# A change to a kernel

A Trainium2 kernel in raw Bass. Each change is traced through the code before it is run; then its result is given, and at the end why.

## The inputs

From the reference program:

~~~python
D_MODEL = 1024
BATCH = 1
SEQ = 256
DEPTH = 2
D_FF = 2816
MLA_HEADS = 4
MLA_Q_LORA = 384
MLA_KV_LORA = 256
MLA_NOPE = 128
MLA_ROPE = 64
MLA_V = 128
MLA_W = MLA_HEADS * MLA_V
MLSTM_HEADS = 4
MLSTM_DH = 128
MLSTM_W = MLSTM_HEADS * MLSTM_DH
MLSTM_CONV = 4
RET_HEADS = 4
RET_DH = 128
RET_W = RET_HEADS * RET_DH
N_BRANCH = 3
Q_BLOCK = 128
CHUNK = 128
ROPE_THETA = 10000.0
NORM_EPS = 1e-5
NEG_INF = -1e30
DN_ALPHA = (2 * DEPTH) ** 0.25
DN_BETA = (8 * DEPTH) ** -0.25
IN_SPLITS = (MLA_Q_LORA, MLA_KV_LORA, MLA_ROPE,
             MLSTM_W, MLSTM_W, MLSTM_W,
             MLSTM_HEADS, MLSTM_HEADS, MLSTM_W,
             RET_W, RET_W, RET_W, RET_W,
             N_BRANCH * D_MODEL)
IN_COLS = sum(IN_SPLITS)
kernel_name = 'hybrid_mla_mlstm_retention_macaron_deepnorm'
~~~

The reference program's inputs, by name, type and shape:

~~~text
x: float32 [1, 256, 1024]
positions: int32 [1, 256]
ffn1_w_gate: float32 [2, 1024, 2816]
ffn1_w_up: float32 [2, 1024, 2816]
ffn1_w_down: float32 [2, 2816, 1024]
ln1_g: float32 [2, 1024]
ln1_b: float32 [2, 1024]
w_in: float32 [2, 1024, 7880]
mla_q_norm_g: float32 [2, 384]
mla_w_uq: float32 [2, 384, 768]
mla_kv_norm_g: float32 [2, 256]
mla_w_ukv: float32 [2, 256, 1024]
mlstm_conv_w: float32 [2, 4, 1024]
mlstm_conv_b: float32 [2, 1024]
mlstm_gate_b: float32 [2, 8]
mlstm_norm_g: float32 [2, 512]
ret_norm_g: float32 [2, 512]
w_br_mla: float32 [2, 512, 1024]
w_br_mlstm: float32 [2, 512, 1024]
w_br_ret: float32 [2, 512, 1024]
gate_b: float32 [2, 3, 1024]
w_out: float32 [2, 1024, 1024]
ln2_g: float32 [2, 1024]
ln2_b: float32 [2, 1024]
ffn2_w_gate: float32 [2, 1024, 2816]
ffn2_w_up: float32 [2, 1024, 2816]
ffn2_w_down: float32 [2, 2816, 1024]
ln3_g: float32 [2, 1024]
ln3_b: float32 [2, 1024]
~~~

## The kernel

This version passes the check below. Parts that the changes do not touch are left out, as marked.

~~~python
from contextlib import ExitStack
import concourse.bass as bass
import numpy as np
from concourse import mybir
F32 = mybir.dt.float32
F32R = mybir.dt.float32r
I32 = mybir.dt.int32
ALU = mybir.AluOpType
ACT = mybir.ActivationFunctionType
AX = mybir.AxisListType
P = 128
DEPTH, SEQ, D_MODEL, D_FF = 2, 256, 1024, 2816
TT = SEQ // P
KC = D_MODEL // P
HEADS, DH = 4, 128
ROPE = 64
Q_LORA, KV_LORA = 384, 256
QC, VC = Q_LORA // P, KV_LORA // P
CONV = 4
EPS = 1e-5
ALPHA = (2 * DEPTH) ** 0.25
MLA_SCALE = (DH + ROPE) ** -0.5
HEAD_SCALE = DH ** -0.5
NEG = -1e30
THETA = 10000.0
FB = 256
NF = D_FF // FB
UNIT = 2048
RING = 3
U_FFN = 3 * NF
MIX_FIXED, MIX_LOOP, MIX_OUT = 23, 18, 4
U_MIX = MIX_FIXED + MIX_LOOP + MIX_OUT
U_LAYER = 2 * U_FFN + U_MIX
FFN_BASE = (0, U_FFN + U_MIX)
MIX_BASE = U_FFN
assert U_LAYER % RING == 0 and U_FFN % RING == 0 and U_MIX % RING == 0
C_MQ, C_MV, C_GATES, C_MO = 704, 1728, 2240, 2248
C_RQ, C_RK, C_RV, C_RG, C_GL = 2760, 3272, 3784, 4296, 4808
PARAM_SIZES = dict(ln_g=24, ln_b=24, q_g=QC, kv_g=VC, conv_w=CONV * 8, conv_b=8, ml_g=4, rt_g=4,
                   gate_b=24, i_b=1, f_b=1)
PARAM_AT, NPAR = {}, 0
# ... lines 42 to 44 left out
CONST_SIZES = dict(ident=P, ones=P, mask=384, pmask=384, decay=HEADS * 384, sel=HEADS * P,
                   invf=2, sign=2, eps=2, one=1)
CONST_AT, NCONST = {}, 0
# ... lines 48 to 50 left out
TWO_PI = 2 * np.pi
PI_A = float(np.float32(6.28125))
PI_B = float(np.float32(np.round((TWO_PI - PI_A) * 2 ** 19) / 2 ** 19))
PI_C = float(np.float32(TWO_PI - PI_A - PI_B))
PI_MAX = 3.1415925
ANGLE_STEPS = 12
ROUND = 1.5 * 2.0 ** 23
def constants():
# ... lines 59 to 62 left out
    c[:, at["ones"]:at["ones"] + P] = 1.0
    lower = np.where(i[None, :] <= i[:, None], 0.0, NEG)
    c[:, at["mask"]:at["mask"] + 128] = lower
    c[:, at["mask"] + 256:at["mask"] + 384] = lower
    upper = np.where(i[None, :] >= i[:, None], 0.0, -NEG)
    c[:, at["pmask"]:at["pmask"] + 128] = upper
    c[:, at["pmask"] + 256:at["pmask"] + 384] = upper
    for h in range(HEADS):
        lg = np.log(1.0 - 2.0 ** (-5.0 - h))
        d = (i[None, :] - i[:, None]).astype(np.float64)
        o = at["decay"] + 384 * h
        c[:, o:o + 128] = c[:, o + 256:o + 384] = np.where(d >= 0, np.exp(lg * d), 0.0)
        c[:, o + 128:o + 256] = np.exp(lg * (d + 128))
        c[h, at["sel"] + h * P:at["sel"] + (h + 1) * P] = 1.0
    for n, half in enumerate((DH // 2, ROPE // 2)):
        c[:, at["invf"] + n] = np.float32(THETA) ** (-(i % half).astype(np.float32) / np.float32(half))
        c[:, at["sign"] + n] = np.where(i % (2 * half) < half, -1.0, 1.0)
# ... lines 80 to 83 left out
def build(nc, a):
    ctx = ExitStack()
    at = [nc.sbuf_base + 31 & ~31]
    def place(name, shape, dt, offset):
        return nc.alloc_sbuf_tensor_at(name, shape, dt, offset=offset)
    def sb(name, shape, dt=F32):
        t = place(name, shape, dt, at[0])
        at[0] += 4 * int(np.prod(shape[1:])) + 31 & ~31
        return t
    def region(nbytes):
        start = at[0]
        at[0] += nbytes
        return start
    def sem(name):
        return ctx.enter_context(nc.semaphore(name))
    cst = sb("cst", [P, NCONST])
    par_all = sb("par_all", [P, DEPTH, NPAR])
    par = sb("par", [P, NPAR])
    angles = sb("angles", [P, 4, SEQ])
    tables = sb("tables", [P, 4, SEQ])
    cos_r, sin_r, cos_m, sin_m = (tables[:, n, :] for n in range(4))
    raw = sb("raw", [P, RING, UNIT])
    whi, wlo = sb("whi", [P, RING, UNIT], F32R), sb("wlo", [P, RING, UNIT], F32R)
    xhi, xlo = sb("xhi", [P, KC, SEQ], F32R), sb("xlo", [P, KC, SEQ], F32R)
    xtok = sb("xtok", [P, TT, D_MODEL])
    stats = sb("stats", [P, TT, 2, 6])
    mv = sb("mv", [P, TT, 2])
    std = sb("std", [P, TT])
    rstd = sb("rstd", [P, TT])
    shift = sb("shift", [P, 1])
    mx = sb("mx", [P, HEADS, 2])
    rowsum = sb("rowsum", [P, HEADS, 2])
    rinv = sb("rinv", [P, HEADS, 2])
    a_col = sb("a_col", [P, TT, HEADS])
    pause, warm = sb("pause", [P, 1]), sb("warm", [P, 1])
    r_u2, r_rows, r_y, r_b = region(24576), region(5120), region(24576), region(15360)
    r_qk, r_mv, r_rq, r_rk = region(8192), region(4096), region(4096), region(4096)
    assert at[0] <= nc.sbuf_top, (at[0], nc.sbuf_top)
    silu = place("silu", [P, 2 * SEQ], F32, r_u2)
# ... lines 123 to 128 left out
    hlo_last = place("hlo_last", [P, 2 * SEQ], F32R, r_u2 + 10240)
    g_row = place("g_row", [P, D_MODEL], F32, r_u2 + 16384)
    b_row = place("b_row", [P, D_MODEL], F32, r_u2 + 20480)
    PADW = SEQ + CONV - 1
    conv_in = place("conv_in", [P, 8, PADW], F32, r_u2)
    rv = place("rv", [P, TT, HEADS * DH], F32, r_u2)
    rg = place("rg", [P, HEADS, SEQ], F32, r_u2 + 4096)
    rot = place("rot", [P, 2 * SEQ], F32, r_u2 + 8320)
    rot_sw = place("rot_sw", [P, 2 * SEQ], F32, r_u2 + 10368)
    bc = place("bc", [P, 2, 2 * SEQ], F32, r_u2 + 12416)
    sc = place("sc", [P, 2, 384], F32, r_u2 + 16512)
    pt = place("pt", [P, 2, 384], F32, r_u2 + 19584)
    row_i = place("row_i", [HEADS, SEQ], F32, r_rows)
    row_f = place("row_f", [HEADS, SEQ], F32, r_rows + 1024)
    row_t = place("row_t", [HEADS, SEQ], F32, r_rows + 2048)
    row_m = place("row_m", [HEADS, 2 * SEQ], F32, r_rows + 3072)
    lat = place("lat", [P, QC + VC, SEQ], F32, r_y)
    lat_sq = place("lat_sq", [P, QC + VC, SEQ], F32, r_y + 5120)
    lhi = place("lhi", [P, QC + VC, SEQ], F32R, r_y + 10240)
    llo = place("llo", [P, QC + VC, SEQ], F32R, r_y + 15360)
    yhi = place("yhi", [P, 3, HEADS, SEQ], F32R, r_y)
    ylo = place("ylo", [P, 3, HEADS, SEQ], F32R, r_y + 12288)
    mhi = place("mhi", [P, KC, SEQ], F32R, r_y)
    mlo = place("mlo", [P, KC, SEQ], F32R, r_y + 12288)
    k_rope = place("k_rope", [P, SEQ], F32, r_b)
    q_nope = place("q_nope", [P, HEADS, SEQ], F32, r_b + 1024)
    q_rope = place("q_rope", [P, 2, SEQ], F32, r_b + 5120)
    k_nope = place("k_nope", [P, HEADS, SEQ], F32, r_b + 7168)
    v_mla = place("v_mla", [P, TT, HEADS * DH], F32, r_b + 11264)
    ht = place("ht", [P, 2, 2 * SEQ], F32, r_b)
    ht_sq = place("ht_sq", [P, 2 * SEQ], F32, r_b + 4096)
    ht_rs = place("ht_rs", [P, 2 * SEQ], F32, r_b + 6144)
    mo = place("mo", [P, HEADS, SEQ], F32, r_b + 8192)
    lat_rs = place("lat_rs", [P, 2 * SEQ], F32, r_b + 13312)
    ml_qk = place("ml_qk", [P, 8, SEQ], F32, r_qk)
    merged = place("merged", [P, KC, SEQ], F32, r_qk)
    ml_v = place("ml_v", [P, TT, HEADS * DH], F32, r_mv)
    gate = place("gate", [P, 4, SEQ], F32, r_mv)
    rq = place("rq", [P, HEADS, SEQ], F32, r_rq)
    rk = place("rk", [P, HEADS, SEQ], F32, r_rk)
    pos_i = place("pos_i", [P, SEQ], I32, r_y)
    pos_f = place("pos_f", [P, SEQ], F32, r_y + 1024)
    ang = place("ang", [P, SEQ], F32, r_y + 2048)
    turns = place("turns", [P, SEQ], F32, r_y + 3072)
    whole = place("whole", [P, SEQ], F32, r_y + 4096)
    ps = ctx.enter_context(nc.psum_tensor("ps", [P, 8, 512], F32))
    def C(name, n=None, off=0):
        o = CONST_AT[name] + off
        return cst[:, o:o + (n or CONST_SIZES[name])]
    def par_col(name, n):
        o = PARAM_AT[name] + n
        return par[:, o:o + 1]
    ident, ones = C("ident"), C("ones")
    square_loaded, const_loaded = sem("square_loaded"), sem("const_loaded")
    x_loaded, out_stored = sem("x_loaded"), sem("out_stored")
    w_loaded = [sem(f"w_loaded{s}") for s in range(RING)]
    w_hi, w_lo, w_used = sem("w_hi"), sem("w_lo"), sem("w_used")
    angle_step, sin_ready, sign_ready = sem("angle_step"), sem("sin_ready"), sem("sign_ready")
    x_turned, x_copied = sem("x_turned"), sem("x_copied")
    par_ready = sem("par_ready")
    silu_done, prod_done, hid_hi, hid_lo = sem("silu_done"), sem("prod_done"), sem("hid_hi"), sem("hid_lo")
    y_cleared = sem("y_cleared")
    rows_loaded = sem("rows_loaded")
    y_bank = sem("y_bank")
    ln_sum, ln_stats, ln_var, ln_std = sem("ln_sum"), sem("ln_stats"), sem("ln_var"), sem("ln_std")
    ln_rstd, ln_shift = sem("ln_rstd"), sem("ln_shift")
    ln_rows0, ln_rows1 = sem("ln_rows0"), sem("ln_rows1")
    ln_turned = sem("ln_turned")
    x_scaled, rows_scaled, xtok_ready = sem("x_scaled"), sem("rows_scaled"), sem("xtok_ready")
    x_hi, x_ready = sem("x_hi"), sem("x_ready")
    lat_copied, lat_squared, lat_summed = sem("lat_copied"), sem("lat_squared"), sem("lat_summed")
    lat_std, lat_rstd, lat_scaled = sem("lat_std"), sem("lat_rstd"), sem("lat_scaled")
    lat_hi, lat_lo = sem("lat_hi"), sem("lat_lo")
    rot_copied, rot_parts, rotated = sem("rot_copied"), sem("rot_parts"), sem("rotated")
    conv_pad, conv_copied, conv_tap, qk_silu = sem("conv_pad"), sem("conv_copied"), sem("conv_tap"), sem("qk_silu")
    q_copied, k_copied, v_copied = sem("q_copied"), sem("k_copied"), sem("v_copied")
# ... lines 205 to 221 left out
    def unit_no(l, k, f=0):
        return l * U_LAYER + f * RING + (k + 1)
    def loaded_no(l, k, f=0):
        return (l * (U_LAYER // RING) + f + (k // RING + 1)) * 16
    free_no = unit_no
    def done_no(l, k, f=0):
        return unit_no(l, k, f) + RING
    def step_no(l, w, f):
        return l * (2 * NF) + f + (w * NF + 1)
    MIX_SIZE = ([2048, 2048, KC * 192] + [2048] * 4 + [QC * 384] * 2 + [VC * 1024] + [2048] * 2
                + [KC * 2 * HEADS] + [2048] * (MIX_FIXED - 13 + MIX_LOOP + MIX_OUT))
    def size_of(k):
        return MIX_SIZE[k - MIX_BASE] if MIX_BASE <= k < MIX_BASE + U_MIX else UNIT
    def flat(ap):
        return ap.rearrange("p a b -> p (a b)")
    def halves(ap):
        return ap.rearrange("p (a b) -> p a b", a=2)
    def twice(table):
        return table.unsqueeze(1).broadcast_to([P, 2, SEQ])
    PROJ = ["c0", "c1", "c2", "qk0", "qk1", "qk2", "qk3", "qn0", "qr", "qn1", "kn0", "kn1", "v0", "v1",
            "mv0", "mv1", "gates", "rq0", "rq1", "rk0", "rk1", "rv0", "rv1", "mo0", "mo1", "rg0", "rg1"]
    SMALL = ["rms", "S0", "S1", "T0", "T1", "pv0", "S2", "S3", "aT", "T2", "T3", "bc0", "bc1", "pv1",
# ... lines 244 to 246 left out
    BANK = {n: 4 + i % 4 for i, n in enumerate(PROJ)} | {n: i % 4 for i, n in enumerate(SMALL)}
    block = ctx.enter_context(nc.Block())
    @block.sync
    def _(sp):
# ... lines 251 to 256 left out
        def load(l, k, src, shape, f=0):
            n = int(np.prod(shape))
            sp.wait_ge(w_lo, free_no(l, k, f))
            sp.dma_start(raw[:, k % RING, 0:n].rearrange("p (a b) -> p a b", a=shape[0]), src)\
              .then_inc(w_loaded[k % RING], 16)
        def chunks(src):
            return src.rearrange("(k p) n -> p k n", p=P)
        def load_in(l, m, lo, n):
            load(l, MIX_BASE + m, chunks(a["w_in"][l, :, lo:lo + n]), (KC, n))
        def load_rows(l, w):
            sp.wait_ge(xtok_ready, l * 6 + (2 * w + 1))
            if w == 1:
                sp.wait_ge(rt_summed, l * 2 + 2)
            for i, dst in enumerate((g_row, b_row)):
                sp.dma_start(dst[:, :], a["ln_rows"][l, w, i, :].partition_broadcast(P)).then_inc(rows_loaded, 16)
        def ffn(l, w):
            base = FFN_BASE[w]
            wg, wu, wd = (a[f"ffn{w + 1}_w_{n}"] for n in ("gate", "up", "down"))
            def cols(src, f):
                return chunks(src[l, :, bass.ds(f * FB, FB)])
            def rows(f):
                return chunks(wd[l, bass.ds(f * FB, FB), :])
# ... lines 279 to 306 left out
                             chunks(a["w_in"][l, :, bass.ds(b * D_MODEL + start, 256)]), (KC, 256), b * 2)
                    load(l, MIX_BASE + 25 + 3 * h, chunks(a["w_br"][l, b, :, 512 * h:512 * h + 512]),
                         (HEADS, 512), b * 2)
            load_rows(l, 1)
            for i in range(MIX_OUT):
                load(l, MIX_BASE + 41 + i, chunks(a["w_out"][l, 256 * i:256 * i + 256, :]), (2, D_MODEL))
        with sp.Fori(0, DEPTH) as l:
            ffn(l, 0)
            mixer(l)
            ffn(l, 1)
        sp.wait_ge(xtok_ready, DEPTH * 6 + 1)
        sp.dma_start(a["out"].rearrange("b (t p) d -> p (b t) d", p=P), xtok[:, :, :]).then_inc(out_stored, 16)
        sp.wait_ge(out_stored, 16)
    @block.gpsimd
    def _(pool):
        pool.wait_ge(w_loaded[RING - 1], 16)
        pool.dma_start(cst[:, 2 * P:], a["consts"][:, 2 * P:]).then_inc(const_loaded, 16)
        pool.dma_start(pos_i[:, :], a["positions"][0, :].partition_broadcast(P)).then_inc(const_loaded, 16)
        pool.dma_start(par_all[:, :, :], a["params"].rearrange("l p n -> p l n")).then_inc(const_loaded, 16)
        pool.wait_ge(const_loaded, 48)
        pool.tensor_copy(pos_f[:, :], pos_i[:, :]).then_inc(angle_step, 1)
        for n in range(4):
            quarter = 0.25 if n % 2 == 0 else 0.0
            s0 = ANGLE_STEPS * n + 1
            pool.wait_ge(angle_step, s0)
            pool.tensor_scalar(ang[:, :], pos_f[:, :], C("invf", 1, n // 2), None, ALU.mult).then_inc(angle_step, 1)
            pool.wait_ge(angle_step, s0 + 1)
            pool.tensor_scalar(turns[:, :], ang[:, :], 1 / TWO_PI, quarter, ALU.mult, ALU.add).then_inc(angle_step, 1)
            pool.wait_ge(angle_step, s0 + 2)
            pool.tensor_scalar(turns[:, :], turns[:, :], ROUND, None, ALU.add).then_inc(angle_step, 1)
            pool.wait_ge(angle_step, s0 + 3)
            pool.tensor_scalar(turns[:, :], turns[:, :], ROUND, None, ALU.subtract).then_inc(angle_step, 1)
            for i, part in enumerate((PI_A, PI_B, PI_C)):
                pool.wait_ge(angle_step, s0 + 4 + 2 * i)
                pool.tensor_scalar(whole[:, :], turns[:, :], part, None, ALU.mult).then_inc(angle_step, 1)
                pool.wait_ge(angle_step, s0 + 5 + 2 * i)
                pool.tensor_tensor(ang[:, :], ang[:, :], whole[:, :], ALU.subtract).then_inc(angle_step, 1)
            pool.wait_ge(angle_step, s0 + 10)
            pool.tensor_scalar(ang[:, :], ang[:, :], quarter * TWO_PI, None, ALU.add).then_inc(angle_step, 1)
            pool.wait_ge(angle_step, s0 + 11)
            pool.tensor_scalar(angles[:, n, :], ang[:, :], PI_MAX, -PI_MAX, ALU.min, ALU.max).then_inc(angle_step, 1)
        pool.wait_ge(angle_step, 4 * ANGLE_STEPS + 1)
        for n in (1, 3):
            pool.tensor_scalar(angles[:, n, :], angles[:, n, :], C("sign", 1, n // 2), None,
                               ALU.mult).then_inc(sign_ready, 1)
        with pool.Fori(0, DEPTH) as l:
            for w in range(3):
                pool.wait_ge(rows_loaded, l * 96 + 32 * (w + 1))
                for t in range(TT):
                    pool.wait_ge(ln_rows1 if t else ln_rows0, l * 6 + (2 * w + 2))
                    pool.tensor_tensor(xtok[:, t, :], z[:, t, :], g_row[:, :], ALU.mult).then_inc(rows_scaled, 1)
                for t in range(TT):
                    pool.wait_ge(rows_scaled, l * 6 + (2 * w + t + 1))
                    pool.tensor_tensor(xtok[:, t, :], xtok[:, t, :], b_row[:, :], ALU.add).then_inc(xtok_ready, 1)
    @block.scalar
    def _(act):
        def hi(l, k, f=0):
            n = size_of(k)
            act.wait_ge(w_loaded[k % RING], loaded_no(l, k, f))
            act.wait_ge(w_used, free_no(l, k, f))
            act.activation(whi[:, k % RING, 0:n], raw[:, k % RING, 0:n], ACT.Copy).then_inc(w_hi, 1)
# ... lines 368 to 373 left out
            def silu_of(j, k, f):
                act.wait_ge(w_used, done_no(l, k, f))
                act.wait_ge(prod_done, step_no(l, w, j))
                act.activation(silu[:, :], ps[:, 4, :], ACT.Silu).then_inc(silu_done, 1)
# ... lines 378 to 388 left out
        def layer_norm(l, w, early):
# ... lines 390 to 393 left out
            def root(t):
                act.wait_ge(ln_var, l * 6 + (2 * w + t + 1))
                act.activation(std[:, t:t + 1], mv[:, t, 1:2], ACT.Sqrt,
                               bias=C("eps", 1, 0 if w == 1 else 1)).then_inc(ln_std, 1)
            def half_rows(c):
                part = slice(512 * c, 512 * c + 512)
                act.activation(z[:, 0, part], z[:, 0, part], ACT.Identity, bias=shift[:, :],
                               scale=rstd[:, 0:1]).then_inc(ln_rows0, 1)
# ... lines 402 to 414 left out
        def mixer(l):
            m0 = MIX_BASE
            def copy(dst, job, lo=0, n=512, func=ACT.Copy, src=slice(0, P)):
                return act.activation(dst, ps[src, BANK[job], lo:lo + n], func)
            def swap(job, half):
                copy(rot[:, :], job)
                for p0 in range(0, P, half):
                    p1 = p0 ^ half
                    last = copy(rot_sw[p0:p0 + half, :], job, src=slice(p1, p1 + half))
                return last
            def exps(h):
                act.wait_ge(s_negmax, l * 4 + (h + 1))
                for q, (c0, c1) in enumerate(((0, P), (P, 3 * P))):
                    last = act.activation(sc[:, h % 2, c0:c1], sc[:, h % 2, c0:c1], ACT.Exp,
                                          bias=mx[:, h, q:q + 1], accum_out=rowsum[:, h, q:q + 1])
                last.then_inc(s_exp, 1)
            def pt_copy(h):
                act.wait_ge(p_turned, l * 4 + (h + 1))
                copy(pt[:, h % 2, :], f"T{h}", 0, 384).then_inc(p_copied, 1)
            def bc_copy(h):
                act.wait_ge(bc_done, l * 4 + (h + 1))
                copy(bc[:, h % 2, :], f"bc{h}").then_inc(bc_copied, 1)
            def decay(h):
                act.wait_ge(decay_arg, l * 4 + (h + 1))
                act.activation(sc[:, h % 2, :], sc[:, h % 2, :], ACT.Exp, scale=-1.0).then_inc(decay_ready, 1)
            def norm_std(n):
                act.wait_ge(h_vars, l * 4 + (n + 1))
                if n:
                    act.wait_ge(h_scaled, l * 4 + n)
                act.activation(ht_rs[:, :], ps[:, BANK[f"{'mr'[n // 2]}_var{n % 2}"], :], ACT.Sqrt,
                               scale=1.0 / DH, bias=C("eps", 1)).then_inc(h_std, 1)
            hi(l, m0 + 3)
            act.wait_ge(sign_ready, 2)
            act.activation(tables[:, :, :], angles[:, :, :], ACT.Sin).then_inc(sin_ready, 1)
            act.wait_ge(w_used, done_no(l, m0))
            copy(flat(lat[:, 0:2, :]), "c0").then_inc(lat_copied, 1)
# ... lines 451 to 475 left out
            act.wait_ge(w_used, done_no(l, m0 + 8))
            act.wait_ge(rotated, l * 6 + 1)
            swap("qr", 32).then_inc(rot_copied, 1)
            copy(flat(q_nope[:, 2:4, :]), "qn1").then_inc(q_copied, 1)
# ... lines 480 to 500 left out
            act.wait_ge(gm_row_ready, l + 1)
            act.activation(row_m[:, SEQ:], row_t[:, :], ACT.Exp, scale=-1.0).then_inc(floor_ready, 1)
            act.wait_ge(w_used, done_no(l, m0 + 13))
            act.wait_ge(rotated, l * 6 + 2)
            swap("rq0", 64).then_inc(rot_copied, 1)
            exps(2)
            exps(3)
            hi(l, m0 + 17)
            act.wait_ge(w_used, done_no(l, m0 + 14))
            act.wait_ge(rotated, l * 6 + 3)
            swap("rq1", 64).then_inc(rot_copied, 1)
            act.wait_ge(mla_done, l * 2 + 1)
# ... lines 513 to 517 left out
            act.wait_ge(w_used, done_no(l, m0 + 15))
            act.wait_ge(rotated, l * 6 + 4)
            swap("rk0", 64).then_inc(rot_copied, 1)
            decay(0)
            decay(1)
            hi(l, m0 + 19)
            act.wait_ge(w_used, done_no(l, m0 + 16))
            act.wait_ge(rotated, l * 6 + 5)
            swap("rk1", 64).then_inc(rot_copied, 1)
            hi(l, m0 + 20)
# ... lines 528 to 547 left out
            for b in range(3):
                turn = l * 3 + b
                for h in range(2):
                    for i in range(3):
# ... lines 552 to 554 left out
                        act.wait_ge(w_used, done_no(l, m0 + 23 + 6 * b + 3 * h + i))
                        act.wait_ge(branch_added, turn * 4 + (2 + i if h else 1))
                        if b == h == 0:
                            act.wait_ge(ml_summed, l * 4 + 4)
# ... lines 559 to 576 left out
    def _(dve):
        def lo(l, k, f=0):
            n = size_of(k)
            dve.wait_ge(w_hi, unit_no(l, k, f))
            dve.tensor_tensor(wlo[:, k % RING, 0:n], raw[:, k % RING, 0:n],
                              whi[:, k % RING, 0:n].bitcast(F32), ALU.subtract).then_inc(w_lo, 1)
# ... lines 583 to 590 left out
            def product(j, k, f):
                dve.wait_ge(silu_done, step_no(l, w, j))
                dve.wait_ge(w_used, done_no(l, k, f))
                dve.wait_ge(hid_lo, step_no(l, w, j))
                dve.tensor_tensor(hid[:, :], silu[:, :], ps[:, 5, :], ALU.mult).then_inc(prod_done, 1)
            def split(j, f, dst_hi=hhi, dst_lo=hlo):
                dve.wait_ge(prod_done, step_no(l, w, j) + 1)
                if f is not None:
                    dve.wait_ge(w_used, done_no(l, base + 4, f))
                dve.tensor_copy(dst_hi[:, :], hid[:, :]).then_inc(hid_hi, 1)
                dve.wait_ge(hid_hi, step_no(l, w, j))
                dve.tensor_tensor(dst_lo[:, :], hid[:, :], dst_hi[:, :].bitcast(F32),
                                  ALU.subtract).then_inc(hid_lo, 1)
# ... lines 604 to 617 left out
        def split_x(pair, stage):
            part = slice(2 * pair, 2 * pair + 2)
            dve.tensor_copy(xhi[:, part, :], xf[:, part, :]).then_inc(x_hi, 1)
            dve.wait_ge(x_hi, stage * 4 + (pair + 1))
            dve.tensor_tensor(xlo[:, part, :], xf[:, part, :], xhi[:, part, :].bitcast(F32),
                              ALU.subtract).then_inc(x_ready, 1)
        def layer_norm(l, w, early):
# ... lines 625 to 630 left out
            def add_x(b):
                t, part = b // 2, slice(512 * (b % 2), 512 * (b % 2) + 512)
                if b < 3:
                    dve.wait_ge(y_bank, turn * 3 + (b + 1))
                else:
                    dve.wait_ge(w_used, done_no(l, MIX_BASE + U_MIX - 1 if w == 1 else FFN_BASE[w // 2] + U_FFN - 1))
                dve.scalar_tensor_tensor(out=z[:, t, part], in0=xtok[:, t, part], scalar=coef, in1=ps[:, b, :],
                                         op0=ALU.mult, op1=ALU.add).then_inc(ln_sum, 1)
            def measure(b):
                dve.wait_ge(ln_sum, turn * 4 + (b + 1))
                dve.bn_stats(stats[:, b // 2, b % 2, :], z[:, b // 2, 512 * (b % 2):512 * (b % 2) + 512])\
                   .then_inc(ln_stats, 1)
            def aggregate(t):
                dve.bn_aggr(mv[:, t, :], flat(stats[:, t, :, :])).then_inc(ln_var, 1)
            def invert(t):
                dve.wait_ge(ln_std, turn * 2 + (t + 1))
                dve.reciprocal(rstd[:, t:t + 1], std[:, t:t + 1]).then_inc(ln_rstd, 1)
                dve.wait_ge(ln_rstd, turn * 2 + (t + 1))
# ... lines 649 to 665 left out
            for c in range(2):
                part = slice(512 * c, 512 * c + 512)
                dve.tensor_scalar(z[:, 1, part], z[:, 1, part], mv[:, 1, 0:1], rstd[:, 1:2],
                                  ALU.subtract, ALU.mult).then_inc(ln_rows1, 1)
# ... lines 670 to 674 left out
            for k in early[2:]:
                lo(l, k)
        def mixer(l):
            m0 = MIX_BASE
            def stt(out, in0, scalar, op0, in1, op1):
                return dve.scalar_tensor_tensor(out=out, in0=in0, scalar=scalar, in1=in1, op0=op0, op1=op1)
            def rotate(r, dst, cos, sin, n=2):
                def wide(x):
                    return halves(x[:, :]) if n == 2 else x[:, 0:SEQ]
                factors = [twice(t) if n == 2 else t for t in (cos, sin)]
                dve.wait_ge(sin_ready, l + 1)
                dve.wait_ge(rot_copied, l * 6 + (r + 1))
                dve.tensor_tensor(wide(rot), wide(rot), factors[0], ALU.mult)
                dve.tensor_tensor(wide(rot_sw), wide(rot_sw), factors[1], ALU.mult).then_inc(rot_parts, 1)
                dve.wait_ge(rot_parts, l * 6 + (r + 1))
                dve.tensor_tensor(dst, wide(rot), wide(rot_sw), ALU.add).then_inc(rotated, 1)
            def conv(i):
                dve.wait_ge(conv_copied, l * 4 + (i + 1))
                dve.wait_ge(conv_pad, l + 1)
                for n, tap in enumerate(range(CONV - 1, -1, -1)):
                    for c, j in enumerate((2 * i, 2 * i + 1)):
                        col = par_col("conv_w", 8 * tap + j)
                        shifted = conv_in[:, j, tap:tap + SEQ]
                        if n == 0:
                            dve.tensor_scalar(ml_qk[:, j, :], shifted, col, par_col("conv_b", j),
                                              ALU.mult, ALU.add).then_inc(conv_tap, 1)
                        else:
                            dve.wait_ge(conv_tap, l * 32 + (8 * i + 2 * (n - 1) + c + 1))
                            stt(ml_qk[:, j, :], shifted, col, ALU.mult, ml_qk[:, j, :], ALU.add).then_inc(conv_tap, 1)
            def scores(h):
                dve.wait_ge(s_done, l * 4 + (h + 1))
                if h >= 2:
                    dve.wait_ge(p_turned, l * 4 + (h - 1))
                stt(sc[:, h % 2, :], ps[:, BANK[f"S{h}"], 0:384], MLA_SCALE, ALU.mult, C("mask"),
                    ALU.add).then_inc(s_masked, 1)
                dve.wait_ge(s_masked, l * 4 + (h + 1))
                for q, (c0, c1) in enumerate(((0, P), (P, 3 * P))):
                    last = dve.tensor_reduce(mx[:, h, q:q + 1], sc[:, h % 2, c0:c1], AX.X, ALU.max)
                last.then_inc(s_max, 1)
                dve.wait_ge(s_max, l * 4 + (h + 1))
                dve.tensor_scalar(mx[:, h, :], mx[:, h, :], -1.0, None, ALU.mult).then_inc(s_negmax, 1)
            def probs(h):
                dve.wait_ge(s_exp, l * 4 + (h + 1))
                dve.reciprocal(rinv[:, h, :], rowsum[:, h, :]).then_inc(s_rsum, 1)
                dve.wait_ge(s_rsum, l * 4 + (h + 1))
                for q, (c0, c1) in enumerate(((0, P), (P, 3 * P))):
                    last = dve.tensor_scalar(sc[:, h % 2, c0:c1], sc[:, h % 2, c0:c1], rinv[:, h, q:q + 1],
                                             None, ALU.mult)
                last.then_inc(s_probs, 1)
            def split_y(n, src):
                hi_p, lo_p = (flat(t[:, n // 2, 2 * (n % 2):2 * (n % 2) + 2, :]) for t in (yhi, ylo))
                dve.tensor_copy(hi_p, src).then_inc(y_hi, 1)
                dve.wait_ge(y_hi, l * 6 + (n + 1))
                dve.tensor_tensor(lo_p, src, hi_p.bitcast(F32), ALU.subtract).then_inc(y_lo, 1)
            def y_mla(p):
                dve.wait_ge(mla_done, l * 2 + (p + 1))
                split_y(p, ps[:, BANK[f"pv{p}"], :])
            def args(h):
                dve.wait_ge(bc_copied, l * 4 + (h + 1))
                dve.wait_ge(a_copied, l + 1)
                if h < 2:
                    dve.wait_ge(p_turned, l * 4 + (h + 3))
                else:
                    dve.wait_ge(ml_summed, l * 4 + (h - 1))
                stt(sc[:, h % 2, 0:SEQ], bc[:, h % 2, 0:SEQ], a_col[:, 0, h:h + 1], ALU.subtract,
                    C("pmask", SEQ), ALU.add)
                stt(sc[:, h % 2, SEQ:384], bc[:, h % 2, P:SEQ], a_col[:, 1, h:h + 1], ALU.subtract,
                    C("pmask", P, SEQ), ALU.add).then_inc(decay_arg, 1)
            def weigh(h):
                dve.wait_ge(ml_scored, l * 4 + (h + 1))
                dve.wait_ge(decay_ready, l * 4 + (h + 1))
                stt(sc[:, h % 2, :], ps[:, BANK[f"mS{h}"], 0:384], HEAD_SCALE, ALU.mult, sc[:, h % 2, :],
                    ALU.mult).then_inc(ml_probs, 1)
            def ml_out(h):
                bank = ps[:, BANK[f"mpv{h}"], :]
                floor = bc[:, h % 2, SEQ:]
                dve.wait_ge(ml_summed, l * 4 + (h + 1))
                stt(floor, bank[:, SEQ:], -1.0, ALU.mult, floor, ALU.max).then_inc(den_step, 1)
                dve.wait_ge(den_step, l * 12 + (3 * h + 1))
                dve.tensor_tensor(floor, bank[:, SEQ:], floor, ALU.max).then_inc(den_step, 1)
                dve.wait_ge(den_step, l * 12 + (3 * h + 2))
                dve.reciprocal(floor, floor).then_inc(den_step, 1)
                dve.wait_ge(den_step, l * 12 + (3 * h + 3))
                dve.tensor_tensor(ht[:, h // 2, (h % 2) * SEQ:(h % 2 + 1) * SEQ], bank[:, 0:SEQ], floor,
                                  ALU.mult).then_inc(h_ready, 1)
            def center(n):
                p = n % 2
                dve.wait_ge(h_means, l * 4 + (n + 1))
                stt(ht[:, p, :], ps[:, BANK[f"{'mr'[n // 2]}_mean{p}"], :], -1.0 / DH, ALU.mult, ht[:, p, :],
                    ALU.add).then_inc(h_centred, 1)
                dve.wait_ge(h_centred, l * 4 + (n + 1))
                if n:
                    dve.wait_ge(h_vars, l * 4 + n)
                dve.tensor_tensor(ht_sq[:, :], ht[:, p, :], ht[:, p, :], ALU.mult).then_inc(h_squared, 1)
            def normalise(n):
# ... lines 770 to 773 left out
                for i in range(2):
                    part = slice(i * SEQ, (i + 1) * SEQ)
                    last = stt(ht[:, p, part], ht[:, p, part], par_col("ml_g" if n < 2 else "rt_g", 2 * p + i),
                               ALU.mult, ht_rs[:, part], ALU.mult)
                last.then_inc(h_scaled, 1)
                dve.wait_ge(mo_ready if n < 2 else rg_ready, l * 2 + (p + 1))
                dve.wait_ge(h_scaled, l * 4 + (n + 1))
                dve.tensor_tensor(ht[:, p, :], ht[:, p, :], flat((mo if n < 2 else rg)[:, 2 * p:2 * p + 2, :]),
                                  ALU.mult).then_inc(h_gated, 1)
                dve.wait_ge(h_gated, l * 4 + (n + 1))
                split_y(n + 2, ht[:, p, :])
            def ret_probs(h):
                dve.wait_ge(rt_scored, l * 4 + (h + 1))
                if h >= 2:
                    dve.wait_ge(rt_summed, l * 2 + 1)
                stt(pt[:, h % 2, :], ps[:, BANK[f"rS{h}"], 0:384], HEAD_SCALE, ALU.mult,
                    C("decay", 384, 384 * h), ALU.mult).then_inc(rt_probs, 1)
            def ret_out(p):
                dve.wait_ge(rt_summed, l * 2 + (p + 1))
                dve.wait_ge(y_lo, l * 6 + (p + 3))
                dve.tensor_copy(ht[:, p, :], ps[:, BANK[f"rpv{p}"], :]).then_inc(rt_copied, 1)
            dve.wait_ge(xtok_ready, l * 6 + 3)
            dve.memset(conv_in[:, :, 0:CONV - 1], 0.0).then_inc(conv_pad, 1)
            lo(l, m0 + 3)
            for i in range(3):
                part = slice(2 * i, min(2 * i + 2, QC + VC))
                dve.wait_ge(lat_copied, l * 3 + (i + 1))
                dve.tensor_tensor(lat_sq[:, part, :], lat[:, part, :], lat[:, part, :],
                                  ALU.mult).then_inc(lat_squared, 1)
                if i < 2:
                    lo(l, m0 + 4 + i)
            rotate(0, k_rope[:, :], cos_m, sin_m, 1)
            lo(l, m0 + 6)
            dve.wait_ge(lat_std, l + 1)
            dve.reciprocal(lat_rs[:, :], lat_rs[:, :]).then_inc(lat_rstd, 1)
            dve.wait_ge(lat_rstd, l + 1)
            for c in range(QC + VC):
                g = par_col("q_g", c) if c < QC else par_col("kv_g", c - QC)
                last = stt(lat[:, c, :], lat[:, c, :], g, ALU.mult,
                           lat_rs[:, 0:SEQ] if c < QC else lat_rs[:, SEQ:], ALU.mult)
            last.then_inc(lat_scaled, 1)
            dve.wait_ge(lat_scaled, l + 1)
            dve.tensor_copy(lhi[:, :, :], lat[:, :, :]).then_inc(lat_hi, 1)
            dve.wait_ge(lat_hi, l + 1)
            dve.tensor_tensor(llo[:, :, :], lat[:, :, :], lhi[:, :, :].bitcast(F32), ALU.subtract).then_inc(lat_lo, 1)
            conv(0)
            lo(l, m0 + 7)
            conv(1)
            lo(l, m0 + 8)
            lo(l, m0 + 9)
            conv(2)
            lo(l, m0 + 10)
            lo(l, m0 + 11)
            rotate(1, q_rope[:, :, :], cos_m, sin_m)
            lo(l, m0 + 12)
            dve.wait_ge(w_used, done_no(l, m0 + 9))
            for t in range(TT):
                dve.tensor_copy(v_mla[:, t, :], ps[:, BANK[f"v{t}"], :]).then_inc(v_copied, 1)
            lo(l, m0 + 13)
            dve.wait_ge(w_used, done_no(l, m0 + 11))
            for t in range(TT):
                dve.tensor_copy(ml_v[:, t, :], ps[:, BANK[f"mv{t}"], :]).then_inc(v_copied, 1)
            lo(l, m0 + 14)
            scores(0)
            scores(1)
            gbank = ps[0:HEADS, BANK["gates"], :]
            dve.wait_ge(w_used, done_no(l, m0 + 12))
            dve.tensor_scalar(row_i[:, :], gbank[:, 0:SEQ], par_col("i_b", 0)[0:HEADS, :], None, ALU.add)
            dve.tensor_scalar(row_f[:, :], gbank[:, SEQ:], par_col("f_b", 0)[0:HEADS, :], None,
                              ALU.add).then_inc(f_pre, 1)
            dve.wait_ge(f_pre, l + 1)
            stt(row_t[:, :], row_f[:, :], -1.0, ALU.mult, row_f[:, :], ALU.max).then_inc(f_abs, 1)
# ... lines 846 to 849 left out
            dve.wait_ge(f_log, l + 1)
            dve.memset(row_m[:, SEQ:], 0.0)
            stt(row_f[:, :], row_f[:, :], 0.0, ALU.min, row_t[:, :], ALU.subtract).then_inc(log_f, 1)
            dve.wait_ge(log_f, l + 1)
            dve.tensor_tensor_scan(row_t[:, :], row_f[:, :], row_m[:, SEQ:], 0.0, ALU.add,
                                   ALU.add).then_inc(g_row_ready, 1)
            dve.wait_ge(g_row_ready, l + 1)
            dve.tensor_tensor(row_i[:, :], row_i[:, :], row_t[:, :], ALU.subtract).then_inc(a_row_ready, 1)
            dve.wait_ge(a_row_ready, l + 1)
            dve.tensor_tensor_scan(row_m[:, 0:SEQ], row_i[:, :], row_i[:, :], 0.0, ALU.max,
                                   ALU.max).then_inc(m_row_ready, 1)
            dve.wait_ge(m_row_ready, l + 1)
            dve.tensor_tensor(row_t[:, :], row_t[:, :], row_m[:, 0:SEQ], ALU.add).then_inc(gm_row_ready, 1)
            lo(l, m0 + 16)
            y_mla(0)
# ... lines 865 to 869 left out
            probs(3)
            rotate(2, rq[:, 0:2, :], cos_r, sin_r)
            lo(l, m0 + 17)
            rotate(3, rq[:, 2:4, :], cos_r, sin_r)
            lo(l, m0 + 18)
            args(0)
# ... lines 876 to 910 left out
            for b in range(3):
                turn = l * 3 + b
                for h in range(2):
# ... lines 914 to 922 left out
                    for c in range(2):
                        part = gate[:, 2 * c:2 * c + 2, :]
                        dst = merged[:, 4 * h + 2 * c:4 * h + 2 * c + 2, :]
                        if b == 0:
                            dve.tensor_tensor(dst, halves(ps[:, 6 + c, :]), part, ALU.mult).then_inc(branch_added, 1)
                        else:
                            dve.tensor_tensor(part, halves(ps[:, 6 + c, :]), part, ALU.mult).then_inc(gate_used, 1)
                    for c in range(2):
                        if b:
                            dst = merged[:, 4 * h + 2 * c:4 * h + 2 * c + 2, :]
                            dve.wait_ge(gate_used, l * 8 + (4 * b + 2 * h + c - 3))
                            dve.wait_ge(branch_added, turn * 4 + (2 * h + c - 2))
                            dve.tensor_tensor(dst, dst, gate[:, 2 * c:2 * c + 2, :], ALU.add).then_inc(branch_added, 1)
                    if b == 2:
                        for i in (2 * h, 2 * h + 1):
# ... lines 938 to 958 left out
    def _(pe):
        def tile3(out, w_hi_ap, w_lo_ap, x_hi_ap, x_lo_ap, start, stop):
            pe.matmul(out, w_hi_ap, x_hi_ap, start=start, stop=False)
            pe.matmul(out, w_hi_ap, x_lo_ap, start=False, stop=False)
            return pe.matmul(out, w_lo_ap, x_hi_ap, start=False, stop=stop)
        def slot(k, width):
            n = size_of(k)
            return tuple(t[:, k % RING, 0:n].rearrange("p (k n) -> p k n", n=width) for t in (whi, wlo))
        def features(out, k, width, cols, xh, xl, n_k, stage=None):
            wh, wl = slot(k, width)
            for kk in range(n_k):
                if stage is not None and kk % 2 == 0:
                    pe.wait_ge(x_ready, stage * 4 + (kk // 2 + 1))
                last = tile3(out, wh[:, kk, cols], wl[:, kk, cols], xh(kk), xl(kk), kk == 0, kk == n_k - 1)
            return last
        def x_h(kk):
            return xhi[:, kk, :]
        def x_l(kk):
            return xlo[:, kk, :]
        def two_chunks(bank, k, width=256, n_k=KC, xh=x_h, xl=x_l, stage=None):
            for c in range(2):
                last = features(ps[:, bank, c * SEQ:(c + 1) * SEQ], k, width, slice(c * P, (c + 1) * P), xh, xl, n_k,
                                None if c else stage)
            return last
        def tokens(k, bank, kk, t_hi, t_lo, start, stop):
            wh, wl = slot(k, D_MODEL)
            cols = slice(512 * (bank % 2), 512 * (bank % 2) + 512)
            for i, (x, w) in enumerate(((t_hi, wh), (t_hi, wl), (t_lo, wh))):
                last = pe.matmul(ps[:, bank, :], x, w[:, kk, cols], start=start and i == 0, stop=stop and i == 2,
                                 skip_group_check=True)
            return last
        def ffn(l, w):
            base = FFN_BASE[w]
            def gate_of(j, k, f):
                pe.wait_ge(w_lo, done_no(l, k, f))
                pe.wait_ge(silu_done, step_no(l, w, j) - 1)
                two_chunks(4, k).then_inc(w_used, 1)
            def up_of(j, k, f):
                pe.wait_ge(w_lo, done_no(l, k, f))
                if j is not None:
                    pe.wait_ge(prod_done, step_no(l, w, j))
                two_chunks(5, k).then_inc(w_used, 1)
            def down_of(j, k, f, last_one=False):
                pe.wait_ge(w_lo, done_no(l, k, f))
                pe.wait_ge(y_cleared, l * 2 + (w + 1))
                pe.wait_ge(hid_lo, step_no(l, w, j) + 1)
                src_hi, src_lo = (hhi_last, hlo_last) if last_one else (hhi, hlo)
                for bank in range(4):
                    for kk in range(2):
                        rows = slice(kk * SEQ + (bank // 2) * P, kk * SEQ + (bank // 2 + 1) * P)
                        last = tokens(k, bank, kk, src_hi[:, rows], src_lo[:, rows], False, True)
                    if last_one and bank < 3:
                        last.then_inc(y_bank, 1)
                last.then_inc(w_used, 1)
            pe.wait_ge(w_lo, done_no(l, base))
            two_chunks(4, base, stage=l * 3 + 2 * w).then_inc(w_used, 1)
            up_of(None, base + 1, 0)
            with pe.Fori(0, NF - 1) as f:
                gate_of(f + 1, base + 2, f)
                up_of(f + 1, base + 3, f)
                down_of(f, base + 4, f)
            down_of(NF - 1, base + 3 * NF - 1, 0, True)
        def layer_norm(l, w):
            for t in range(TT):
                for k in range(KC):
                    if k % 4 == 0:
                        pe.wait_ge(ln_rows1 if t else ln_rows0, l * 6 + (2 * w + k // 4 + 1))
                    last = pe.transpose(ps[:, 4 + k // 2, (k % 2) * SEQ + t * P:(k % 2) * SEQ + (t + 1) * P],
                                        z[:, t, k * P:(k + 1) * P], ident)
                    if t == 1 and k % 2:
                        last.then_inc(ln_turned, 1)
        def mixer(l):
            m0 = MIX_BASE
            def project(m, job):
                pe.wait_ge(w_lo, done_no(l, m0 + m))
                two_chunks(BANK[job], m0 + m).then_inc(w_used, 1)
            def half_tokens(m, jobs, cols):
                pe.wait_ge(w_lo, done_no(l, m0 + m))
                wh, wl = slot(m0 + m, 256)
                for t, job in enumerate(jobs):
                    tok = slice(t * P, (t + 1) * P)
                    for kk in range(KC):
                        last = tile3(ps[:, BANK[job], cols:cols + 256], xhi[:, kk, tok], xlo[:, kk, tok],
                                     wh[:, kk, :], wl[:, kk, :], kk == 0, kk == KC - 1)
                last.then_inc(w_used, 1)
            def latent(off):
                return (lambda kk: lhi[:, off + kk, :]), (lambda kk: llo[:, off + kk, :])
            def mla_scores(h):
                r = slice(64 * (h % 2), 64 * (h % 2) + 64)
                out = ps[:, BANK[f"S{h}"], :]
                for q, (lo_c, hi_c, n) in enumerate(((0, P, P), (P, 3 * P, SEQ))):
                    tok = slice(q * P, (q + 1) * P)
                    pe.matmul(out[:, lo_c:hi_c], q_nope[:, h, tok], k_nope[:, h, 0:n], start=True, stop=False)
                    last = pe.matmul(out[:, lo_c:hi_c], q_rope[r, h // 2, tok], k_rope[r, 0:n], start=False, stop=True)
                last.then_inc(s_done, 1)
            def mla_turn(h):
                pe.wait_ge(s_probs, l * 4 + (h + 1))
                for src in range(3):
                    last = pe.transpose(ps[:, BANK[f"T{h}"], src * P:(src + 1) * P],
                                        sc[:, h % 2, src * P:(src + 1) * P], ident)
                last.then_inc(p_turned, 1)
            def values(out, v, h, probs):
                cols = slice(h * DH, (h + 1) * DH)
                pe.matmul(out[:, 0:SEQ], v[:, 0, cols], probs[:, 0:SEQ], start=True, stop=False)
                return pe.matmul(out[:, P:SEQ], v[:, 1, cols], probs[:, SEQ:384], start=False, stop=True)
            def mla_values(p):
                for i in range(2):
                    pe.wait_ge(p_copied, l * 4 + (2 * p + i + 1))
                    last = values(ps[:, BANK[f"pv{p}"], i * SEQ:(i + 1) * SEQ], v_mla, 2 * p + i, pt[:, i, :])
                last.then_inc(mla_done, 1)
            def ret_values(p):
                for i in range(2):
                    pe.wait_ge(rt_probs, l * 4 + (2 * p + i + 1))
                    last = values(ps[:, BANK[f"rpv{p}"], i * SEQ:(i + 1) * SEQ], rv, 2 * p + i, pt[:, i, :])
                last.then_inc(rt_summed, 1)
            def key_scores(job, q, k, h):
                out = ps[:, BANK[job], :]
                pe.matmul(out[:, 0:SEQ], k[:, h, 0:P], q[:, h, :], start=True, stop=True)
                return pe.matmul(out[:, SEQ:384], k[:, h, P:SEQ], q[:, h, P:SEQ], start=True, stop=True)
            def ml_scores(h):
                key_scores(f"mS{h}", ml_qk[:, 0:4, :], ml_qk[:, 4:8, :], h).then_inc(ml_scored, 1)
            def ret_scores(h):
                key_scores(f"rS{h}", rq, rk, h).then_inc(rt_scored, 1)
            def ml_values(h):
                out, weights = ps[:, BANK[f"mpv{h}"], :], sc[:, h % 2, :]
                pe.wait_ge(ml_probs, l * 4 + (h + 1))
                values(out[:, 0:SEQ], ml_v, h, weights)
                pe.matmul(out[:, SEQ:], ones, weights[:, 0:SEQ], start=True, stop=False)
                pe.matmul(out[:, SEQ + P:], ones, weights[:, SEQ:384], start=False, stop=True).then_inc(ml_summed, 1)
            def spread(h):
                pe.matmul(ps[:, BANK[f"bc{h}"], :], C("sel", P, h * P)[0:HEADS, :], row_m[:, :],
                          start=True, stop=True).then_inc(bc_done, 1)
            def means(n):
                pe.matmul(ps[:, BANK[f"{'mr'[n // 2]}_mean{n % 2}"], :], ones, ht[:, n % 2, :],
                          start=True, stop=True).then_inc(h_means, 1)
            def variances(n):
                pe.wait_ge(h_squared, l * 4 + (n + 1))
                pe.matmul(ps[:, BANK[f"{'mr'[n // 2]}_var{n % 2}"], :], ones, ht_sq[:, :],
                          start=True, stop=True).then_inc(h_vars, 1)
            pe.wait_ge(w_lo, done_no(l, m0))
            two_chunks(BANK["c0"], m0, stage=l * 3 + 1).then_inc(w_used, 1)
            project(1, "c1")
            pe.wait_ge(w_lo, done_no(l, m0 + 2))
            features(ps[:, BANK["c2"], 0:SEQ], m0 + 2, 192, slice(0, P), x_h, x_l, KC)
            last = features(ps[0:ROPE, BANK["c2"], SEQ:], m0 + 2, 192, slice(P, 192), x_h, x_l, KC)
            last.then_inc(w_used, 1)
            project(3, "qk0")
# ... lines 1106 to 1120 left out
            for i in range(2):
                k = m0 + 7 + i
                pe.wait_ge(w_lo, done_no(l, k))
                if i == 0:
                    pe.wait_ge(conv_copied, l * 4 + 2)
                else:
                    pe.wait_ge(conv_copied, l * 4 + 3)
                two_chunks(BANK[f"qn{i}"], k, 384, QC, q_h, q_l)
                features(ps[:, BANK["qr"], i * SEQ:(i + 1) * SEQ], k, 384, slice(2 * P, 3 * P), q_h, q_l, QC)\
                    .then_inc(w_used, 1)
            k = m0 + 9
# ... lines 1132 to 1161 left out
            last.then_inc(w_used, 1)
            pe.wait_ge(rotated, l * 6 + 2)
            mla_scores(0)
            mla_scores(1)
# ... lines 1166 to 1226 left out
            ml_values(3)
            pe.wait_ge(rotated, l * 6 + 6)
            pe.wait_ge(ml_probs, l * 4 + 4)
            ret_scores(0)
# ... lines 1231 to 1248 left out
            for b in range(3):
                turn = l * 3 + b
                for h in range(2):
                    for i in range(2):
                        k = m0 + 23 + 6 * b + 3 * h + i
                        pe.wait_ge(w_lo, done_no(l, k))
                        pe.wait_ge(gates_ready, turn * 4 + (2 + i if h else 1))
                        if b == h == 0:
                            pe.wait_ge(rg_ready, l * 2 + 2)
# ... lines 1258 to 1319 left out
    def columns(v):
        return np.asarray(v).reshape(DEPTH, -1, P).transpose(0, 2, 1)
    def rows_as_column(v):
        out = np.zeros((DEPTH, P, 1), np.float32)
        out[:, :HEADS, 0] = v
        return out
# ... lines 1326 to 1339 left out
def kernel(**inputs):
    import concourse.bacc as bacc
    from concourse.bass_utils import run_bass_kernel_spmd
    arrays = lay_out(inputs)
    nc = bacc.Bacc("TRN2", target_bir_lowering=False, num_devices=1)
    a = {n: nc.dram_tensor(n, v.shape, mybir.dt.from_np(v.dtype), kind="ExternalInput").ap()
         for n, v in arrays.items()}
    a["out"] = nc.dram_tensor("out", (1, SEQ, D_MODEL), F32, kind="ExternalOutput").ap()
    build(nc, a)
    r = run_bass_kernel_spmd(nc, [arrays], core_ids=[0])
    return r.results[0]["out"]
~~~

## The check

Each version is built for the chip and then run in the instruction-level simulator with its race detector on. The run must end, and the outputs must be finite and agree with the reference within bounds. A version can fail by a data race, a semaphore race, a deadlock, NaN or inf, wrong values, a read of memory that it has not written, or a refusal by the build. The simulator fills memory that was never written with NaN and refuses most reads of bytes that still belong to an earlier tile.

## Change 1, to the kernel above

~~~diff
--- before.py
+++ after.py
@@ -99,7 +99,7 @@
     cst = sb("cst", [P, NCONST])
     par_all = sb("par_all", [P, DEPTH, NPAR])
     par = sb("par", [P, NPAR])
-    angles = sb("angles", [P, 4, SEQ])
+    q_rope = sb("q_rope", [P, HEADS, SEQ])
     tables = sb("tables", [P, 4, SEQ])
     cos_r, sin_r, cos_m, sin_m = (tables[:, n, :] for n in range(4))
     raw = sb("raw", [P, RING, UNIT])
@@ -141,7 +141,8 @@
     row_i = place("row_i", [HEADS, SEQ], F32, r_rows)
     row_f = place("row_f", [HEADS, SEQ], F32, r_rows + 1024)
     row_t = place("row_t", [HEADS, SEQ], F32, r_rows + 2048)
-    row_m = place("row_m", [HEADS, 2 * SEQ], F32, r_rows + 3072)
+    rows_all = place("rows_all", [P, 2 * SEQ], F32, r_rows + 3072)
+    row_m = rows_all[0:HEADS, :]
     lat = place("lat", [P, QC + VC, SEQ], F32, r_y)
     lat_sq = place("lat_sq", [P, QC + VC, SEQ], F32, r_y + 5120)
     lhi = place("lhi", [P, QC + VC, SEQ], F32R, r_y + 10240)
@@ -152,7 +153,6 @@
     mlo = place("mlo", [P, KC, SEQ], F32R, r_y + 12288)
     k_rope = place("k_rope", [P, SEQ], F32, r_b)
     q_nope = place("q_nope", [P, HEADS, SEQ], F32, r_b + 1024)
-    q_rope = place("q_rope", [P, 2, SEQ], F32, r_b + 5120)
     k_nope = place("k_nope", [P, HEADS, SEQ], F32, r_b + 7168)
     v_mla = place("v_mla", [P, TT, HEADS * DH], F32, r_b + 11264)
     ht = place("ht", [P, 2, 2 * SEQ], F32, r_b)
@@ -160,6 +160,7 @@
     ht_rs = place("ht_rs", [P, 2 * SEQ], F32, r_b + 6144)
     mo = place("mo", [P, HEADS, SEQ], F32, r_b + 8192)
     lat_rs = place("lat_rs", [P, 2 * SEQ], F32, r_b + 13312)
+    angles = place("angles", [P, 4, SEQ], F32, r_qk)
     ml_qk = place("ml_qk", [P, 8, SEQ], F32, r_qk)
     merged = place("merged", [P, KC, SEQ], F32, r_qk)
     ml_v = place("ml_v", [P, TT, HEADS * DH], F32, r_mv)
@@ -186,6 +187,7 @@
     angle_step, sin_ready, sign_ready = sem("angle_step"), sem("sin_ready"), sem("sign_ready")
     x_turned, x_copied = sem("x_turned"), sem("x_copied")
     par_ready = sem("par_ready")
+    zeros_ready = sem("zeros_ready")
     silu_done, prod_done, hid_hi, hid_lo = sem("silu_done"), sem("prod_done"), sem("hid_hi"), sem("hid_lo")
     y_cleared = sem("y_cleared")
     rows_loaded = sem("rows_loaded")
@@ -319,6 +321,8 @@
         sp.wait_ge(out_stored, 16)
     @block.gpsimd
     def _(pool):
+        pool.memset(q_rope[:, :, :], 0.0).then_inc(zeros_ready, 1)
+        pool.memset(rows_all[:, :], 0.0).then_inc(zeros_ready, 1)
         pool.wait_ge(w_loaded[RING - 1], 16)
         pool.dma_start(cst[:, 2 * P:], a["consts"][:, 2 * P:]).then_inc(const_loaded, 16)
         pool.dma_start(pos_i[:, :], a["positions"][0, :].partition_broadcast(P)).then_inc(const_loaded, 16)
@@ -687,7 +691,14 @@
                 dve.tensor_tensor(wide(rot), wide(rot), factors[0], ALU.mult)
                 dve.tensor_tensor(wide(rot_sw), wide(rot_sw), factors[1], ALU.mult).then_inc(rot_parts, 1)
                 dve.wait_ge(rot_parts, l * 6 + (r + 1))
-                dve.tensor_tensor(dst, wide(rot), wide(rot_sw), ALU.add).then_inc(rotated, 1)
+                if dst is None:
+                    dve.wait_ge(zeros_ready, 2)
+                    for i in range(2):
+                        r_h = slice(ROPE * i, ROPE * i + ROPE)
+                        last = dve.tensor_tensor(q_rope[r_h, i::2, :], wide(rot)[r_h], wide(rot_sw)[r_h], ALU.add)
+                    last.then_inc(rotated, 1)
+                else:
+                    dve.tensor_tensor(dst, wide(rot), wide(rot_sw), ALU.add).then_inc(rotated, 1)
             def conv(i):
                 dve.wait_ge(conv_copied, l * 4 + (i + 1))
                 dve.wait_ge(conv_pad, l + 1)
@@ -824,7 +835,7 @@
             conv(2)
             lo(l, m0 + 10)
             lo(l, m0 + 11)
-            rotate(1, q_rope[:, :, :], cos_m, sin_m)
+            rotate(1, None, cos_m, sin_m)
             lo(l, m0 + 12)
             dve.wait_ge(w_used, done_no(l, m0 + 9))
             for t in range(TT):
@@ -1044,12 +1055,11 @@
             def latent(off):
                 return (lambda kk: lhi[:, off + kk, :]), (lambda kk: llo[:, off + kk, :])
             def mla_scores(h):
-                r = slice(64 * (h % 2), 64 * (h % 2) + 64)
                 out = ps[:, BANK[f"S{h}"], :]
                 for q, (lo_c, hi_c, n) in enumerate(((0, P, P), (P, 3 * P, SEQ))):
                     tok = slice(q * P, (q + 1) * P)
                     pe.matmul(out[:, lo_c:hi_c], q_nope[:, h, tok], k_nope[:, h, 0:n], start=True, stop=False)
-                    last = pe.matmul(out[:, lo_c:hi_c], q_rope[r, h // 2, tok], k_rope[r, 0:n], start=False, stop=True)
+                    last = pe.matmul(out[:, lo_c:hi_c], q_rope[:, h, tok], k_rope[:, 0:n], start=False, stop=True)
                 last.then_inc(s_done, 1)
             def mla_turn(h):
                 pe.wait_ge(s_probs, l * 4 + (h + 1))
@@ -1086,7 +1096,7 @@
                 pe.matmul(out[:, SEQ:], ones, weights[:, 0:SEQ], start=True, stop=False)
                 pe.matmul(out[:, SEQ + P:], ones, weights[:, SEQ:384], start=False, stop=True).then_inc(ml_summed, 1)
             def spread(h):
-                pe.matmul(ps[:, BANK[f"bc{h}"], :], C("sel", P, h * P)[0:HEADS, :], row_m[:, :],
+                pe.matmul(ps[:, BANK[f"bc{h}"], :], C("sel", P, h * P), rows_all[:, :],
                           start=True, stop=True).then_inc(bc_done, 1)
             def means(n):
                 pe.matmul(ps[:, BANK[f"{'mr'[n // 2]}_mean{n % 2}"], :], ones, ht[:, n % 2, :],
~~~

### Trace

1. The diff in order.
 - `angles` leaves its own space. `q_rope` takes that place as `[P, HEADS, SEQ]`, up from `[P, 2, SEQ]` at `r_b + 5120`.
 - `row_m` becomes partitions 0..3 of a new `rows_all` `[P, 512]` at `r_rows + 3072`.
 - `angles` is placed at `r_qk`, where `ml_qk` and `merged` also start.
 - Semaphore `zeros_ready` is added. Pool gets two memsets, over `q_rope` and `rows_all`.
 - `rotate` gains a `dst is None` branch writing two 64-partition halves of `q_rope`; call 1 uses it.
 - `mla_scores` contracts 128 partitions of `q_rope[:, h]` with `k_rope`.
 - `spread` contracts 128 partitions of `sel` with `rows_all`.

2. Space. The old `angles` is 4·256·4 = 4096 bytes per partition, and the new `q_rope` is also 4·256·4 = 4096. The later bases do not move. `rows_all` ends at 3072 + 2048 = 5120, exactly `region(5120)`. `angles` covers the first 4096 of the 8192 bytes of `r_qk`. Nothing grows.

3. Is the new `rotate` write shaped and indexed right? For i = 0, `q_rope[0:64, 0::2, :]` selects heads 0 and 2, shape [64, 2, 256]. `wide(rot)` is `halves(...)`, [128, 2, 256], cut to [64, 2, 256]. For i = 1, partitions 64..127 go to heads 1 and 3. The old read was `q_rope[r, h // 2, tok]` with r at 64·(h % 2): head 3 was chunk 1, upper half. The new layout puts chunk 1, upper half, in head 3. The two SBUF inputs start in the same quadrant, 0 or 2, so the Vector hang rule of the Trainium skill has no case here. Both instructions write disjoint cells, and the increment sits on the second; Vector is a strict FIFO, so the second finishes after the first. The mapping holds.

4. Are the other cells of `q_rope` zero, and finite against `k_rope`? `pool.memset(q_rope[:, :, :], 0.0)` and the second memset each add 1 to `zeros_ready`, and DVE has `dve.wait_ge(zeros_ready, 2)`, reachable only by both. The wait precedes the first `q_rope` write. In layer 1 the count is still 2 and the wait passes; nothing rewrites the zero halves. PE reads after `pe.wait_ge(rotated, l * 6 + 2)`, which is behind that wait. `k_rope` is written on all partitions by `rotate(0, k_rope[:, :], ...)`; the old heads read both halves of it. Zero times finite adds nothing.

5. Does `spread` read unwritten bytes? Rows 4..127 of `rows_all` come from the Pool memset. DVE passes `zeros_ready` 2 before the later `dve.memset(row_m[:, SEQ:], 0.0)`, so the memset cannot land on new rows. The wait in front of `spread` is among omitted lines, but its true data comes through DVE and then ACT (`floor_ready`), both behind that point. The `sel` constant is written only as `c[h, ...] = 1.0`; the array's initial fill is omitted. Other uses of `r_rows` in the printed placements stop at 3072. `row_m` is now a view, and slicing a view is already done in `par_col("i_b", 0)[0:HEADS, :]`. The operands are SBUF float32 starting at partition 0.

6. Pool start. The two memsets have no input and write separate buffers, with nothing earlier in either. The `angle_step` and `sign_ready` chains keep their counts: four turns of 12 after the first copy, giving 49. Whether an omitted placement (lines 123 to 128) also uses `r_qk` during the first FFN cannot be read; it is not guessed at.

7. First life of `angles`, layer 0. Pool writes it, then `sign_ready` reaches 2. ACT waits `act.wait_ge(sign_ready, 2)` and runs `act.activation(tables[:, :, :], angles[:, :, :], ACT.Sin).then_inc(sin_ready, 1)`. Does DVE overwrite `ml_qk[:, 0..3]`, the same bytes, too early? `conv(0)` is issued after `rotate(0, ...)`, which has `dve.wait_ge(sin_ready, l + 1)`, 1 at l = 0. Sin has completed by then. Layer 0 reads good angles.

8. Is Sin executed again in layer 1? The activation stands inside `def mixer(l)` on ACT. Its increment is 1 and the consumer waits for l + 1, which is 2 at l = 1. Only a second execution can supply 2; with a single one, DVE would hang in the passing kernel. So Sin runs once per layer and reads `angles` again.

9. What do those bytes hold at l = 1? Pool's angle code stands before its `pool.Fori(0, DEPTH)` and runs once. In layer 0, `conv` writes `ml_qk[:, j, :]` for j = 0..7 at `r_qk`, and later the branch loop with b = 0, h = 0 writes `merged[:, 0:2, :]` and `merged[:, 2:4, :]`. One row is 256·4 = 1024 bytes, so rows 0..3 of `merged` are exactly the 4096 bytes of `angles`. b = 1 and b = 2 add into them. No printed line rebuilds `angles`.

10. Consequence at l = 1. `tables[:, 0, :]`, used as `cos_r`, becomes sin of layer 0's `merged` chunk 0 rather than a cosine; `sin_r`, `cos_m` and `sin_m` become sines of chunks 1, 2 and 3. `rotate(0..)` of layer 1 then turns `k_rope`, `q_rope`, `rq` and `rk` by these numbers. The retention scores depend wholly on `rq` and `rk`, so that branch changes completely, and the MLA scores lose their rope part. Both feed the final output through the gates.

11. Could this be reported as a race or unwritten read instead? The bytes are written. Layer 0's `merged` is split by DVE and multiplied by PE; layer 0's second FFN then chains DVE, PE and ACT through `w_lo`, `w_used` and `w_hi` before ACT enters mixer(1). Layer 1's `conv(0)` again waits behind `sin_ready` 2. The accesses are ordered, just carrying the wrong content. `merged` is finite, so NaN is not indicated; how the simulator treats Sin arguments beyond its range is not stated by the Trainium skill.

12. Weighing. The zero-padded contractions close by `zeros_ready` 2 and the head mapping. The certain fault is the second read of `angles` after `merged` has taken its bytes: on every schedule layer 1 gets wrong rotation tables. An omitted occupant of `r_qk` during the first FFN is a lesser possibility of a race. The forecast is finite but wrong output.

Verdict before the run: it gives wrong values (chance of passing: 3 in 100).

### Result

The version read memory that it had not written, or went out of bounds.

~~~text
RuntimeError: Attempt to read data for sbuf tensor angles_110 (id: 67) accessed memory that's potentially conflicting with
  - merged_112 (line 88, 
~~~

## Trying a fix

Steps 8 and 9 found this fault: the read of `angles_110` is ACT's per-layer Sin, and `merged_112` is the tile that took the same 4096 bytes at `r_qk` in layer 0. The list after "line 88," is cut. Sin must run once, before the loop.

~~~diff
--- before.py
+++ after.py
@@ -365,4 +365,6 @@
     @block.scalar
     def _(act):
+        act.wait_ge(sign_ready, 2)
+        act.activation(tables[:, :, :], angles[:, :, :], ACT.Sin).then_inc(sin_ready, 1)
         def hi(l, k, f=0):
             n = size_of(k)
@@ -449,6 +451,4 @@
                                scale=1.0 / DH, bias=C("eps", 1)).then_inc(h_std, 1)
             hi(l, m0 + 3)
-            act.wait_ge(sign_ready, 2)
-            act.activation(tables[:, :, :], angles[:, :, :], ACT.Sin).then_inc(sin_ready, 1)
             act.wait_ge(w_used, done_no(l, m0))
             copy(flat(lat[:, 0:2, :]), "c0").then_inc(lat_copied, 1)
@@ -687,5 +687,5 @@
                     return halves(x[:, :]) if n == 2 else x[:, 0:SEQ]
                 factors = [twice(t) if n == 2 else t for t in (cos, sin)]
-                dve.wait_ge(sin_ready, l + 1)
+                dve.wait_ge(sin_ready, 1)
                 dve.wait_ge(rot_copied, l * 6 + (r + 1))
                 dve.tensor_tensor(wide(rot), wide(rot), factors[0], ALU.mult)
~~~

Sin now reads `angles` once, before `conv(0)` or `merged` can write `r_qk`, and `tables` keeps its own space for both layers. The DVE wait drops to the single increment. The new risk is a startup deadlock: Pool waits for `w_loaded[RING - 1]`, and the omitted code that first raises `w_lo` must not stand on ACT. An omitted `sin_ready` wait or occupant of `r_qk` is a smaller risk. Chance of passing: 80 in 100.

The patched version passed the check.

The patched version passed, with `angles` still at `r_qk`; it was not run on a chip. That bears out that the second execution of Sin was the fault and that ACT can wait for `sign_ready` at its start without a deadlock. The patch cures it: `tables` has its own space and is filled once, before `conv(0)` can write `r_qk`. ACT now waits for Pool's whole angle chain before anything else that it does. Sin did not have to stand before the loop: filling `angles` anew for each layer's Sin, ordered after the last use of `merged`, would also remove the fault (not run). The forecast's words on the code that first raises `w_lo` were a guess at left-out lines.

## Why change 1 failed

The rule comes from the check's text: the simulator refuses most reads of bytes that still belong to an earlier tile, here `merged`, which wrote them last. Before the change `angles` had its own `sb` space, so each layer's Sin read the same intact values.

The message names no instruction, but `merged` is first written after layer 0's Sin and after Pool's own reads of `angles`, so the refused read is the layer 1 Sin. The version without that read passed. By the code, a chip would be harmed: layer 1 would take its rotation tables from `merged` values (not run).

The trace in hindsight. Steps 8 to 10 reached the cause. Step 11 went wrong in choosing the failure class. It answered the question of an unwritten read with "The bytes are written", which covers only half of the check's rule on reads. The check also "refuses most reads of bytes that still belong to an earlier tile", and step 9 had already shown that the bytes belonged to `merged` under another name.

Step 12 thus carried the run on to an output comparison. The refusal comes at the read, before any wrong value can be compared, so the forecast should have been a refused read. The wrong values of step 10 describe what a chip would get, by the code; not run.

The trace named no second certain fault. The possible early occupant of `r_qk` in step 12 was left open; the patched version keeps `angles` there and passed, so the check found no such conflict.

To carry over. When a buffer is moved into a shared region, check whether it is read again after another name has written those bytes and before it is filled again. A later turn of the layer loop counts as such a read. Under this check, most such reads are refused at once, before any output is compared.
